# A change to a kernel

A Trainium2 kernel in raw Bass. Each change is traced through the code before it is run; then its result is given, and at the end why.

## The inputs

From the reference program:

~~~python
D_MODEL = 1024
BATCH = 1
SEQ = 256
DEPTH = 1
MIX_WIDTH = 512
N_BRANCH = 4
MLA_HEADS = 8
QK_NOPE = 64
QK_ROPE = 32
V_HEAD = 64
Q_LORA = 384
KV_LORA = 256
ROPE_THETA = 10000.0
Q_BLOCK = 128
POOL_WINDOWS = (2, 4, 8, 16)
POOL_GROUP = MIX_WIDTH // 4
SSD_HEADS = 8
SSD_HEADDIM = 64
SSD_GROUPS = 2
SSD_STATE = 64
SSD_CHUNK = 128
CONV_WIDTH = 4
SSD_XBC = SSD_HEADS * SSD_HEADDIM + 2 * SSD_GROUPS * SSD_STATE
LRU_BLOCKS = 8
LRU_BLOCK = MIX_WIDTH // LRU_BLOCKS
LRU_C = 8.0
D_FF = 4 * D_MODEL
PLE_DIM = 256
EPS = 1e-6
SPLIT_SIZES = (Q_LORA, KV_LORA, QK_ROPE,
               MIX_WIDTH,
               MIX_WIDTH, SSD_XBC, SSD_HEADS,
               MIX_WIDTH, MIX_WIDTH,
               N_BRANCH * D_MODEL)
IN_COLS = sum(SPLIT_SIZES)
DEPTH_2 = 2
HEAD_DIM = 64
N_HEADS = D_MODEL // HEAD_DIM
ATTN_WIDTH = N_HEADS * HEAD_DIM
ATTN_SCALE = HEAD_DIM ** -0.5
N_MIXERS = 4
ROW_CHUNK = 128
REL_BUCKETS = 32
REL_MAX_DIST = 2048
SB_CLIP = 60.0
NSA_KV_HEADS = 4
def setup_inputs(seed=0):
    out = dict(first_inputs(seed))
    for name, value in second_inputs(seed + 1).items():
        if name != "x":
            out[name + "_2"] = value
    return out
def setup_inputs(seed=0):
    import zlib
    import numpy as np
    out = dict(_drawn_inputs(seed))
    spreads = {}
    factors = {'q_norm': 8.0,
     'kv_norm': 2.879,
     'lru_b_a': 60.42,
     'lru_b_i': 30.833,
     'g_ple': 4.548,
     'rel_table_2': 6.982,
     'ln2_g_2': 8.77,
     'ln2_b_2': 11.67,
     'ssd_conv_b': 4.332}
    for name, (base, spread) in spreads.items():
        noise = np.random.default_rng([zlib.crc32(name.encode()), seed]).standard_normal(out[name].shape)
        drawn = base * np.exp(spread * noise) if base else spread * noise
        out[name] = jnp.asarray(drawn.astype(out[name].dtype))
    for name, factor in factors.items():
        out[name] = (out[name] * factor).astype(out[name].dtype)
    return out
~~~

## The kernel

This version passes the check below. Parts that the changes do not touch are left out, as marked.

~~~python
from contextlib import ExitStack
import numpy as np
import concourse.bass as bass
from concourse import mybir
F32 = mybir.dt.float32
BF16 = mybir.dt.bfloat16
F16 = mybir.dt.float16
I32 = mybir.dt.int32
ALU = mybir.AluOpType
ACT = mybir.ActivationFunctionType
AX = mybir.AxisListType
P = 128
S = 256
T = S // P
D = 1024
KD = D // P
MIX = 512
KM = MIX // P
# ... lines 19 to 29 left out
H2 = 16
# ... lines 31 to 34 left out
NEG = -1e30
W_POW, A_POW = 2.0 ** 8, 2.0 ** 3
SUM_POW = W_POW * A_POW
H_POW = 4.0
RING = 6
HALF = 2048
HIS = 4
FF0, DIL0, DOUT0, MOE0, SBI0, SBO0, MOE1 = 24, 43, 61, 63, 87, 93, 95
# ... lines 43 to 45 left out
def half_shapes(n):
# ... lines 47 to 52 left out
    cols = {0: 384, 1: 296, 4: 384, 6: 384}.get(n, 512)
# ... lines 54 to 70 left out
def constants():
# ... lines 72 to 97 left out
    relmask = np.where(rel, f(0), f(NEG)).astype(f)
# ... lines 99 to 103 left out
def build(nc, a, out):
    ctx = ExitStack()
    with ctx:
        sems = {}
        def sig(name):
            if name not in sems:
                sems[name] = ctx.enter_context(nc.semaphore(name))
            return sems[name]
        def sb(name, shape, dt=F32):
            return ctx.enter_context(nc.sbuf_tensor(name, shape, dt))
        w_ring = sb("w_ring", [P, RING, HALF])
        w_hi = sb("w_hi", [P, HIS, HALF // 2])
        x_tok = sb("x_tok", [P, T, D])
        x_norm = sb("x_norm", [P, T, D])
# ... lines 118 to 124 left out
        lru_w = sb("lru_w", [P, 2, KM, P])
        pool_w = sb("pool_w", [P, KM, P])
        ARENA = 24640
        arena = sb("arena", [P, ARENA])
        ps = ctx.enter_context(nc.psum_tensor("ps", [P, 8, 512], F32))
        ident, flip = mats[:, 0, :], mats[:, 1, :]
# ... lines 131 to 161 left out
        gbw = ln_gb[:, :, :].rearrange("p a n -> p (a n)")
# ... lines 163 to 197 left out
        pT = hilo(u_om[:, T * DE:2 * T * DE])
        pos_i = sb("pos_i", [P, T], I32)
# ... lines 200 to 210 stand in the diff
        a_head = sb("a_head", [P, MH])
        zc_mask = sb("zc_mask", [P, S])
        hid_hi, hid_lo = (half(u).rearrange("p (k s) -> p k s", s=S) for u in (arena[:, 0:4096], arena[:, 4096:8192]))
        hid_tmp = [arena[:, o:o + 1024] for o in (8192, 9216)]
        actw = actT[:, :, :].rearrange("p k s -> p (k s)")
        act16 = hilo(actw)
# ... lines 217 to 232 left out
        u_q2 = take(3 * KD * S)
        q2T = u_q2.rearrange("p (g c s) -> p g c s", g=3, c=KD)
        k2T = take(3 * KD * S).rearrange("p (g c s) -> p g c s", g=3, c=KD)
# ... lines 236 to 247 stand in the diff
        onehot = eT_dil[0:32, 16:400]
        sb_sets = tuple(arena[:, o:o + 768].rearrange("p (h s) -> p h s", h=2)
# ... lines 250 to 262 left out
        rel_dram = nc.dram_tensor("rel_rows_dram", [H2, 384], F32, kind="Internal").ap()
        block = ctx.enter_context(nc.Block())
        EVAC, _n = [], {"A": 0, "D": 0}
# ... lines 266 to 271 stand in the diff
        def staged(i, *stages):
            for stage, behind in stages:
                if 0 <= i - behind < H2 // 2:
                    stage(i - behind)
# ... lines 276 to 278 left out
        def _(sp):
# ... lines 280 to 282 left out
            def place_free(h, later=0):
                if h >= RING:
                    sp.wait_ge(sig("w_used"), h - RING + 1 + later)
            def halves(n, w, c0):
                k0 = 0
                for h in (2 * n, 2 * n + 1):
                    kn, c = HSHAPE[h]
                    place_free(h)
                    sp.dma_start(place(h), w[:, k0:k0 + kn, c0:c0 + c]).then_inc(sig(f"w_landed{h % RING}"), 16)
                    k0 += kn
            def latent(n):
                for h in (2 * n, 2 * n + 1):
                    k = slice(4 * (h % 2), 4 * (h % 2) + 4)
                    dst = place(h)
                    sp.dma_start(dst[:, :, 0:288], w_in[:, k, C_KV:C_KV + 288]).then_inc(sig(f"w_landed{h % RING}"), 16)
                    sp.dma_start(dst[:, :, 288:296], w_in[:, k, C_DT:C_DT + 8]).then_inc(sig(f"w_landed{h % RING}"), 16)
            sp.dma_start(x_norm[:, :, :], a["x"].rearrange("o (t p) d -> (o p) t d", p=P)).then_inc(sig("ld_x"), 16)
# ... lines 300 to 309 left out
            sp.dma_start(pool_w[:, :, :], a["w_pool"].rearrange("o g c d -> (o c) g d")).then_inc(sig("ld_pool"), 16)
# ... lines 311 to 341 left out
            sp.dma_start(relmask, a["c_relmask"].rearrange("p (g s) -> p g s", g=3)).then_inc(sig("ld_rel"), 16)
# ... lines 343 to 357 left out
            def dil_group(g):
                for s in range(6):
                    for i in range(2):
                        h = 2 * (DIL0 + s) + i
                        place_free(h, g * 12)
                        sp.dma_start(place(h), w[:, 4 * i:4 * i + 4, bass.ds(g * 3 * D + 512 * s, 512)])\
                            .then_inc(sig(f"w_landed{h % RING}"), 16)
            with sp.Fori(0, 3) as g:
                dil_group(g)
            def gb(m):
# ... lines 368 to 374 stand in the diff
                wg = a["exp_w_gate_2"][layer].rearrange("e (k p) n -> p e k n", p=P)
                wu = a["exp_w_up_2"][layer].rearrange("e (k p) n -> p e k n", p=P)
                wd = a["exp_w_down_2"][layer].rearrange("e (k p) n -> p e k n", p=P)
                def gate_up(j, b):
                    for i in range(2):
                        h = 2 * (n0 + b) + i
                        place_free(h, j * 6)
                        dst = place(h).rearrange("p (o k) n -> p o k n", o=1)
                        for c, w in ((slice(0, DE), wg), (slice(DE, 2 * DE), wu)):
                            sp.dma_start(dst[:, :, :, c], w[:, bass.ds(2 * j + b, 1), 4 * i:4 * i + 4, :])\
                                .then_inc(sig(f"w_landed{h % RING}"), 16)
                def down(j):
                    for i in range(2):
                        h = 2 * (n0 + 2) + i
                        place_free(h, j * 6)
                        sp.dma_start(place(h).rearrange("p (o k) n -> p o k n", o=1), wd[:, bass.ds(2 * j + i, 1), :, :])\
                            .then_inc(sig(f"w_landed{h % RING}"), 16)
                gate_up(0, 0)
                if gains is not None:
                    gb(gains)
                gate_up(0, 1)
                down(0)
                with sp.Fori(1, NE // 2) as j:
                    gate_up(j, 0)
                    gate_up(j, 1)
                    down(j)
# ... lines 401 to 420 left out
        def _(pool):
# ... lines 422 to 440 left out
            def full(norm, bias):
                pool.wait_ge(sig("xn0_ready"), norm)
                pool.wait_ge(sig("xn1_ready"), norm)
                for t in range(T):
                    ins = pool.tensor_tensor(x_tok[:, t, :], x_norm[:, t, :], ln_gb[:, 0, :], ALU.mult)
                if bias:
                    pool.drain()
                    for t in range(T):
                        ins = pool.tensor_tensor(x_tok[:, t, :], x_tok[:, t, :], ln_gb[:, 1, :], ALU.add)
                ins.then_inc(sig("x_full"), 1)
            pool.wait_ge(sig("ld_gb"), 16)
            full(5, False)
            pool.wait_ge(sig("bias_h"), 1)
# ... lines 454 to 468 stand in the diff
        @block.tensor
        def _(pe):
            def weights(h, later=0):
                pe.wait_ge(sig("w_lo"), h + 1 + later)
                return operands(h)
            def transposes(i, src, chunks, sem_name, first_bank=4):
                for k in range(chunks):
                    for t in range(T):
                        o = (k % 2) * 256 + t * P
                        ins = pe.transpose(ps[:, first_bank + k // 2, o:o + P], src[:, t, k * P:(k + 1) * P], ident)
# ... lines 479 to 485 stand in the diff
                    pe.wait_ge(sig("xp_dve"), 4 * i)
                if before is not None:
                    idle_turns(12, before)
                for t in range(T):
                    pe.wait_ge(sig(f"xn{t}_ready"), i + 1)
                    for k in range(KD):
                        o = (k % 2) * 256 + t * P
                        ins = pe.transpose(ps[:, 4 + k // 2, o:o + P], x_norm[:, t, k * P:(k + 1) * P], ident)
                        if t == T - 1:
                            ins.then_inc(sig("xp_pe"), 1)
            def act_ready(i, b):
                if i is not None:
                    pe.wait_ge(sig("xp_dve"), 4 * i + 2 + 2 * b)
            def gemm_tok(n, bank, cols, turn=None, first=False, aT=act16, later=0, ready=act_ready):
                for b in range(2):
                    ready(turn, b)
                    w_h, w_l = weights(2 * n + b, later)
                    for t in range(T):
                        hi, lo = slice(t * P, (t + 1) * P), slice(S + t * P, S + (t + 1) * P)
                        for k in range(4):
                            kk = 4 * b + k
                            for i, (u, v) in enumerate(((hi, w_h), (hi, w_l), (lo, w_h))):
                                ins = pe.matmul(ps[:, bank + t, 0:cols], aT[:, kk, u], v[:, k, :], start=(kk + i == 0),
                                                stop=(kk == KD - 1 and i == 2), skip_group_check=True)
                        if first and b and t == 0:
                            ins.then_inc(sig("first_tile"), 1)
                    ins.then_inc(sig("w_used"), 1)
            def gemm_T(n, bank, chunks, between=None):
                for b in range(2):
                    w_h, w_l = weights(2 * n + b)
                    for c in range(chunks):
                        o, cols = (c % 2) * S, slice(c * P, (c + 1) * P)
                        for k in range(4):
                            kk = 4 * b + k
                            for i, (v, u) in enumerate(((w_h, 0), (w_h, S), (w_l, 0))):
                                ins = pe.matmul(ps[:, bank + c // 2, o:o + S], v[:, k, cols], act16[:, kk, u:u + S],
                                                start=(kk + i + c % 2 == 0), stop=(kk == KD - 1 and i == 2),
                                                skip_group_check=True)
# ... lines 524 to 532 left out
            pe.transpose(ps[:, 0, 0:NPROW], prow[0:NPROW, 0:P], ident[0:NPROW, 0:NPROW]).then_inc(sig("params_T"), 1)
# ... lines 534 to 564 left out
            for b, k0, kn in ((0, 0, 2), (1, 2, 1)):
                w_h, w_l = weights(10 + b)
                for t in range(T):
                    hi, lo = slice(t * P, (t + 1) * P), slice(S + t * P, S + (t + 1) * P)
                    for h in range(2):
                        c = slice(h * 384, (h + 1) * 384)
                        for k in range(kn):
                            for i, (u, v) in enumerate(((hi, w_h), (hi, w_l), (lo, w_h))):
                                ins = pe.matmul(ps[:, 4 + 2 * t + h, 0:384], cT[:, k0 + k, u], v[:, k, c],
                                                start=(k0 + k + i == 0), stop=(k0 + k == 2 and i == 2),
                                                skip_group_check=True)
# ... lines 576 to 747 left out
            def split_T(n, aT, bank, ready, later=0):
                for b in range(2):
                    ready(b)
                    w_h, w_l = weights(2 * n + b, later)
                    for c in range(4):
                        for k in range(4):
                            kk = 4 * b + k
                            cols = slice(c * P, (c + 1) * P)
                            pe.matmul(ps[:, bank + c, :], w_h[:, k, cols], aT[:, kk, :], start=(kk == 0), stop=False,
                                      skip_group_check=True)
# ... lines 758 to 769 left out
            for i in range(8):
# ... lines 771 to 785 left out
                if i == 0:
                    pe.wait_ge(sig("ff1_out"), 8)
                    pe.wait_ge(sig("ld_rel"), 48)
                    pe.matmul(ps[0:H2, 5, 0:384], rel_tab, onehot, start=True, stop=True).then_inc(sig("rel_pe"), 1)
# ... lines 790 to 807 left out
            def qkv(n0, g, base, aT, ready):
                for s in range(6):
# ... lines 810 to 812 left out
                    else:
                        gemm_tok(n0 + s, (s % 2) * 4, 512, None, False, aT, g * 12)
            pe.wait_ge(sig("ple_gate"), 3)
            act_transposes(4)
            idle_turns(4, 0)
# ... lines 818 to 876 stand in the diff
                idle_turns(4, 0)
                pe.wait_ge(sig("xp_act"), 4 * turn + 4)
                pe.wait_ge(sig("xp_dve"), 4 * turn + 4)
# ... lines 880 to 904 left out
                def down(b, j, last=False):
                    pe.wait_ge(sig("moe_hT"), NE * layer + 1 + b + j * 2)
                    w_h, w_l = weights(2 * (n0 + 2) + b, j * 6)
                    for t in range(T):
                        for f in range(2):
                            c = slice(f * S + t * P, f * S + (t + 1) * P)
                            for u, v in ((hT_hi, w_h), (hT_hi, w_l), (hT_lo, w_h)):
                                for h in range(2):
                                    ins = pe.matmul(ps[:, 2 * t + h, :], u[:, b, c], v[:, f, h * 512:(h + 1) * 512],
                                                    start=False, stop=(last and f == 1 and u is hT_lo),
                                                    skip_group_check=True)
# ... lines 916 to 927 left out
                    down(1, j, last)
                pe.wait_ge(sig("aT_lo"), 4 * layer + 1)
# ... lines 930 to 943 stand in the diff
            def sb_scores(m):
                if m >= 2:
                    pe.wait_ge(sig("sb_zc"), m - 1)
                for j in range(2):
                    r, b = slice(64 * j, 64 * j + 64), 2 * (m % 2) + j
# ... lines 949 to 951 left out
            def sb_r(m):
# ... lines 953 to 955 left out
                for j in range(2):
                    pe.matmul(ps[:, 4 + j, 0:384], low, sb_l[m][:, j, :], start=True, stop=False,
                              skip_group_check=True)
                    ins = pe.matmul(ps[:, 4 + j, P:S], ones, sb_l[m][:, j, S:384], start=False, stop=True,
                                    skip_group_check=True)
# ... lines 961 to 972 left out
            for i in range(H2 // 2 + 6):
                if 1 <= i < 4:
                    idle_turns((8, 12, 8)[i - 1], 7)
                staged(i, (sb_pv, 6), (sb_scores, -1), (sb_r, 3))
            def sb_o_ready(_, b):
# ... lines 978 to 984 stand in the diff
                for k in (2 * b, 2 * b + 1):
                    dst, src = actT[:, k, :], ps[:, 4 + b, (k % 2) * S:(k % 2) * S + S]
                    if norm is None:
                        ins = copy(dst, src, pcols(gains, k) if gains else 1.0)
                    else:
                        c = NPROW + 16 * norm + k
                        ins = copy(dst, src, pcol[:, c:c + 1], pcol[:, c + 8:c + 9])
                    ins.then_inc(sig(done), 1)
        @block.scalar
        def _(act):
            def copy(dst, src, scale=1.0, bias=None):
                if bias is not None:
                    return act.activation(dst, src, ACT.Identity, scale=scale, bias=bias)
                return act.activation(dst, src, ACT.Copy, scale=scale)
            def hi(h, used=0, turns=0):
                kn, c = HSHAPE[h]
                act.wait_ge(sig(f"w_landed{h % RING}"), LANDED[h] + turns)
                if hi_free(h) > 0:
                    act.wait_ge(sig("w_used"), hi_free(h) + used)
                copy(hi16(h)[:, 0:kn * c], w_ring[:, h % RING, 0:kn * c], W_POW).then_inc(sig("w_hi"), 1)
# ... lines 1005 to 1009 left out
            def turned_high(i, gains):
                for k in range(KD):
                    if k % 2 == 0:
                        act.wait_ge(sig("xp_pe"), KD * i + k + 2)
                    ins = copy(act16[:, k, 0:S], ps[:, 4 + k // 2, (k % 2) * S:(k % 2) * S + S],
                               pcols(gains, k) if gains else A_POW)
                    if k % 2:
                        ins.then_inc(sig("xp_act"), 1)
# ... lines 1018 to 1020 left out
            copy(x_norm[:, 1, :], x_norm[:, 1, :], rstd[:, 1:2]).then_inc(sig("xn1_ready"), 1)
# ... lines 1022 to 1032 left out
            copy(cq, bank_pair(0, 384), 1.0 / SUM_POW).then_inc(sig("out_by_act"), 1)
# ... lines 1034 to 1036 left out
            copy(up, bank_pair(2, 512), 1.0 / SUM_POW).then_inc(sig("out_by_act"), 1)
# ... lines 1038 to 1089 left out
            def mla_exp(h):
# ... lines 1091 to 1093 left out
                act.activation(probs[:, P:384], probs[:, P:384], ACT.Exp, bias=mx[:, 1:2],
                               accum_out=den[:, d + 1:d + 2]).then_inc(sig("mla_exp"), 1)
# ... lines 1096 to 1102 left out
            def lru_sigmoid(i):
                act.wait_ge(sig("lru_pe"), i + 1)
                dst, bias = ((lru_r, "lru_b_a"), (lru_i, "lru_b_i"))[i]
                for c in range(KM):
                    ins = act.activation(dst[:, c, :], ps[:, 6 + c // 2, (c % 2) * S:(c % 2) * S + S], ACT.Sigmoid,
                                         bias=pcols(bias, c))
# ... lines 1109 to 1166 left out
            copy(bias_h, rel_spread[:, :, ::-1]).then_inc(sig("bias_h"), 1)
# ... lines 1168 to 1171 left out
            act.activation(x_norm[:, :, 0:512], ps[:, 4:6, :], ACT.Sigmoid, scale=1.0 / SUM_POW).then_inc(sig("ple_gate"), 1)
# ... lines 1173 to 1185 left out
            def qkv(n0, g, last, unsplit):
                for s in range(6):
                    act.wait_ge(sig("w_used"), 2 * (n0 + s + 1) + g * 12)
                    if s < 4:
                        d = (q2T, k2T)[s // 2][:, bass.ds(g, 1), 4 * (s % 2):4 * (s % 2) + 4, :]
                        copy(d.rearrange("p o c s -> p (o c) s"), banks(s)[1], (0.125 if s < 2 else 1.0) / SUM_POW)\
                            .then_inc(sig("qkv_low"), 1)
                    for h in (2 * (n0 + s) + 5, 2 * (n0 + s) + 6):
                        if not last or h + 12 * g < unsplit:
                            hi(h, g * 12, g * 32)
# ... lines 1196 to 1217 stand in the diff
                    hi(h, j * 6, j * LAND_BY[h])
                def next_split(b, j, last):
                    for h in (2 * b, 2 * b + 1):
                        if not last:
                            split(6 + h, j)
                        elif layer == 0:
                            hi(2 * SBI0 + h)
                for h in range(4):
                    split(h)
                turned(act, copy, turn, None, "xp_act", 0, 2 * layer)
                act.wait_ge(sig("xp_dve"), 4 * turn + 4)
                act.drain()
                for t in range(T):
                    copy(aT_hi[:, :, t * P:(t + 1) * P], actT[:, :, t * P:(t + 1) * P], A_POW).then_inc(sig("aT_hi"), 1)
                act.wait_ge(sig("logits"), layer + 1)
                act.activation(score, ps[:, 0, 0:T * NE], ACT.Exp, scale=-1.0).then_inc(sig("router_exp"), 1)
                def silu(b, j):
                    act.wait_ge(sig("w_used"), 2 * (n0 + b + 1) + j * 6)
                    act.activation(e_silu[:, b, :, :], ps[:, 4 + 2 * b:6 + 2 * b, 0:DE], ACT.Silu, scale=1.0 / SUM_POW)\
                        .then_inc(sig("moe_silu"), 1)
                def h_high(b, j):
                    act.wait_ge(sig("moe_hT_pe"), NE * layer + 1 + b + j * 2)
                    copy(hT_hi[:, b, :], ps[:, 4 + 2 * b, :]).then_inc(sig("moe_hT_hi"), 1)
                def pair(j, last):
                    silu(0, j)
                    split(4, j)
                    split(5, j)
                    h_high(0, j)
                    next_split(0, j, last)
                    silu(1, j)
                    h_high(1, j)
                    if not last:
                        next_split(1, j, last)
# ... lines 1251 to 1260 stand in the diff
            for h in (2, 3, 4):
                hi(2 * SBI0 + h)
            qkv(SBI0, 0, True, 2 * MOE1 - 1)
            def sb_exp(m):
                act.wait_ge(sig("sb_d"), m + 1)
                act.activation(sb_z[m], sb_z[m], ACT.Exp).then_inc(sig("sb_exp"), 1)
            def sb_high(m):
                act.wait_ge(sig("sb_pv"), m + 1)
                copy(act16[:, m, 0:S], ps[:, 6 + m % 2, 0:S], A_POW).then_inc(sig("sb_hi"), 1)
            for g in range(H2 // 4 + 2):
# ... lines 1271 to 1280 left out
                for m in new:
                    act.activation(sb_l[m], sb_l[m], ACT.Ln, bias=1.0).then_inc(sig("sb_ln"), 1)
# ... lines 1283 to 1289 stand in the diff
                if bias is not None:
                    return dve.tensor_scalar(dst, src, scale, bias, ALU.mult, ALU.add)
                return dve.tensor_scalar(dst, src, scale, None, ALU.mult)
            def lo(h, more=0):
                kn, c = HSHAPE[h]
                dve.wait_ge(sig("w_hi"), h + 1 + more)
                dve.scalar_tensor_tensor(out=lo16(h)[:, 0:kn * c], in0=w_ring[:, h % RING, 0:kn * c], scalar=W_POW,
                                         in1=hi16(h)[:, 0:kn * c], op0=ALU.mult, op1=ALU.subtract)\
                    .then_inc(sig("w_lo"), 1)
# ... lines 1299 to 1306 left out
            def turned_low(i, gains, pairs=range(KD // 2)):
                for m in pairs:
                    dve.wait_ge(sig("xp_act"), 4 * i + m + 1)
                    for k in (2 * m, 2 * m + 1):
                        ins = remainder(act16, k, 4 + m, pcols(gains, k) if gains else A_POW)
                    ins.then_inc(sig("xp_dve"), 1)
# ... lines 1313 to 1322 stand in the diff
                for t in range(T):
                    dve.tensor_tensor_reduce(junk[:, t, 0:cols], src[:, t, :], src[:, t, :], 1.0, 0.0, ALU.mult, ALU.add,
# ... lines 1325 to 1329 left out
            def scale_tile(n, t, mean=None):
# ... lines 1331 to 1336 left out
                ins.then_inc(sig(f"xn{t}_ready"), 1)
# ... lines 1338 to 1352 left out
            mean_square(x_norm, D, 0, junk).then_inc(sig("ms_ready"), 1)
            dve.wait_ge(sig("rstd_ready"), 1)
            scaled(x_norm[:, 0, :], x_norm[:, 0, :], rstd[:, 0:1]).then_inc(sig("xn0_ready"), 1)
# ... lines 1356 to 1698 left out
            def embedded(t, h):
                ts = slice(0, T) if t is None else slice(t, t + 1)
                xn, xt = (v[:, ts, 512 * h:512 * h + 512] for v in (x_norm, x_tok))
# ... lines 1702 to 1716 left out
            for _ in range(2):
                dve.engine_nop().then_inc(sig("qkv_out"), 1)
# ... lines 1719 to 1737 left out
                        if not last or h + 12 * g < unsplit:
                            lo(h, g * 12)
# ... lines 1740 to 1785 stand in the diff
                                         in1=ln_gb[:, 0, :], op0=ALU.subtract, op1=ALU.mult)
                dve.drain()
# ... lines 1788 to 1792 left out
            def layer_norm(m):
# ... lines 1794 to 1801 left out
                if not after_experts:
                    dve.wait_ge(sig("w_used"), 2 * (DOUT0, SBO0)[m // 2] + 2)
# ... lines 1804 to 1834 left out
            def experts(layer, n0, turn):
                turned(dve, scaled, turn, None, "xp_dve", 1, 2 * layer)
                dve.wait_ge(sig("xp_act"), 4 * turn + 4)
                dve.drain()
                for t in range(T):
                    c = slice(t * P, (t + 1) * P)
                    dve.wait_ge(sig("aT_hi"), 4 * layer + t + 1)
                    dve.scalar_tensor_tensor(out=aT_lo[:, :, c], in0=actT[:, :, c], scalar=A_POW, in1=aT_hi[:, :, c],
                                             op0=ALU.mult, op1=ALU.subtract).then_inc(sig("aT_lo"), 1)
# ... lines 1844 to 1906 left out
            def split(n0, r, j=0):
                lo(2 * n0 + r, j * 6)
# ... lines 1909 to 1918 stand in the diff
                dve.wait_ge(sig("aT_hi"), 3 + i)
                dve.scalar_tensor_tensor(out=sbq16[:, k, S:2 * S], in0=actT[:, k, :], scalar=A_POW,
                                         in1=sbq16[:, k, 0:S], op0=ALU.mult, op1=ALU.subtract)\
# ... lines 1922 to 1936 left out
            def sb_rest(m):
                dve.wait_ge(sig("sb_r"), m + 1)
                dve.tensor_tensor(sb_z[m], sb_z[m], ps[:, 4:6, 0:384], ALU.subtract).then_inc(sig("sb_d"), 1)
            def sb_low(m):
                dve.wait_ge(sig("sb_hi"), m + 1)
                dve.scalar_tensor_tensor(out=act16[:, m, S:2 * S], in0=ps[:, 6 + m % 2, 0:S], scalar=A_POW,
                                         in1=act16[:, m, 0:S], op0=ALU.mult, op1=ALU.subtract).then_inc(sig("sb_lo"), 1)
            for i in range(H2 // 2 + 7):
                staged(i, (sb_clip, 0), (sb_sp, 3), (sb_rest, 4), (sb_ln_in, 0), (sb_low, 7))
                if i == 8:
                    lo(2 * MOE1 - 1)
# ... lines 1948 to 1954 stand in the diff
              "rel_table_2", "router_w_2", "ln1_g_2", "ln1_b_2", "ln2_g_2", "ln2_b_2",
              "exp_w_gate_2", "exp_w_up_2", "exp_w_down_2", "dil_w_in_2", "dil_w_out_2", "sb_w_in_2",
# ... lines 1957 to 1977 left out
~~~

## The check

Each version is built for the chip and then run in the instruction-level simulator with its race detector on. The run must end, and the outputs must be finite and agree with the reference within bounds. A version can fail by a data race, a semaphore race, a deadlock, NaN or inf, wrong values, a read of memory that it has not written, or a refusal by the build. The simulator fills memory that was never written with NaN and refuses most reads of bytes that still belong to an earlier tile.

## Change 1, to the kernel above

~~~diff
--- before.py
+++ after.py
@@ -200,11 +200,11 @@
         router_w = sb("router_w", [P, KD, NE])
         bn_part = sb("bn_part", [P, T, 2, 6])
         bn_mv = sb("bn_mv", [P, T, 2])
-        mx4 = sb("mx4", [P, 4])
+        mx8 = sb("mx8", [P, 8])
         ms_part = sb("ms_part", [P, 2, T])
         pos_f = sb("pos_f", [P, T])
-        zero16 = sb("zero16", [P, 640], BF16)
-        den = sb("den", [P, 8])
+        zero16 = sb("zero16", [P, 512], BF16)
+        den = sb("den", [P, 16])
         sp_v, sp_a, sp_e = (sb(f"softplus_{n}", [P, 20]) for n in "vae")
         decays = sb("decays", [P, 8])
         decay8, neg_decay8 = decays[:, 0:4], decays[:, 4:8]
@@ -236,12 +236,19 @@
         v2 = take(3 * T * D).rearrange("p (g t n) -> p g t n", g=3, t=T)
         bias_h = take(H2 * S).rearrange("p (h s) -> p h s", h=H2)
         relmask = take(3 * S).rearrange("p (g s) -> p g s", g=3)
-        bm = gbw[:, 0:2 * 3 * S].rearrange("p (b g s) -> p b g s", b=2, g=3)
         eT_dil = take(1152)
-        e_two = ((actw[:, 0:384], actw[:, 384:1152]), (gbw[:, 1536:1920], actw[:, 1152:1920]))
-        eT_two = ((eT_dil[:, 0:384], eT_dil[:, 384:1152]),
-                  (pool_w[:, :, :].rearrange("p g n -> p (g n)")[:, 0:384],
-                   lru_w[:, :, :, :].rearrange("p i c n -> p (i c n)")[:, 0:768]))
+        xnw = x_norm[:, :, :].rearrange("p t n -> p (t n)")
+        lruw = lru_w[:, :, :, :].rearrange("p i c n -> p (i c n)")
+        poolw = pool_w[:, :, :].rearrange("p g n -> p (g n)")
+        DP = 2 * DOUT0 % RING
+        ring_back = [w_ring[:, DP + i, HALF // 2:HALF] for i in range(3)]
+        dil_e0 = ((xnw[:, 1536:1920], gbw[:, 1536:1920]), (eT_dil[:, 768:1152], poolw[:, 0:384]),
+                  (ring_back[2][:, 0:384], ring_back[2][:, 384:768]))
+        dil_e1 = ((xnw[:, 0:768], xnw[:, 768:1536]), (eT_dil[:, 0:768], lruw[:, 0:768]),
+                  (ring_back[0][:, 0:768], ring_back[1][:, 0:768]))
+        bm = [gbw[:, 768 * b:768 * b + 768].rearrange("p (g s) -> p g s", g=3) for b in range(2)]
+        bm.append(w_ring[:, DP:DP + 3, HALF - S:HALF])
+        dil_o = lruw[:, 768:1024]
         rel_row = eT_dil[0:H2, 400:784]
         rel_tab = eT_dil[0:32, 0:H2]
         rel_spread = v2.rearrange("p g t n -> p (g t n)")[:, 0:H2 * S].rearrange("p (h s) -> p h s", h=H2)
@@ -266,6 +273,9 @@
         for e in "ADAADDAD" + "A" * 8:
             _n[e] += 1
             EVAC.append((sig("out_by_act" if e == "A" else "out_by_dve"), _n[e]))
+        def dil_turned(m, i):
+            eng, n = (("act", 1), ("dve", 1), ("act", 2), ("dve", 2), ("dve", 3), ("act", 3))[i]
+            return sig("dil_eT_" + eng), 3 * m + n
         w_in = a["w_in"].rearrange("o (k p) n -> (o p) k n", p=P)
         def norm_count(n, t):
             return 3 + T * (n - 3) + t + 1
@@ -368,7 +378,7 @@
                 layer, name = m // 2, ("ln1", "ln2")[m % 2]
                 sp.wait_ge(sig("x_full"), m + 1)
                 if m == 0:
-                    sp.wait_ge(sig("dil_pT_pe"), H2)
+                    sp.wait_ge(sig("dil_pv"), KD)
                 sp.dma_start(ln_gb[:, 0, :], bcast(a[name + "_g_2"], D, layer * D)).then_inc(sig("ld_gb"), 16)
                 sp.dma_start(ln_gb[:, 1, :], bcast(a[name + "_b_2"], D, layer * D)).then_inc(sig("ld_gb"), 16)
             def experts(layer, n0, gains=None):
@@ -454,15 +464,17 @@
             pool.wait_ge(sig("ld_rel"), 16 * 3)
             pool.drain()
             for h in range(H2):
-                if h >= 2:
-                    pool.wait_ge(sig("dil_max"), h - 1)
-                pool.tensor_tensor(bm[:, h % 2, :, :], relmask, bias_h[:, h:h + 1, :].broadcast_to([P, 3, S]), ALU.add)\
+                if h == 2:
+                    pool.wait_ge(sig("w_lo"), 2 * DOUT0 + 3)
+                if h >= 3:
+                    pool.wait_ge(sig("dil_max"), 3 * ((h - 3) // 2) + 3)
+                pool.tensor_tensor(bm[h % 3], relmask, bias_h[:, h:h + 1, :].broadcast_to([P, 3, S]), ALU.add)\
                     .then_inc(sig("bm"), 1)
             for m in range(4):
                 rsqrt_tiles(6 + m)
                 if m < 3:
                     pool.wait_ge(sig("ld_gb"), 16 + 32 * (m + 1))
-                    full((7, 8, 9)[m], True)
+                    full((6, 7, 8)[m], True)
         def pcols(name, i):
             c = PROW[name] + i
             return pcol[:, c:c + 1]
@@ -479,7 +491,7 @@
                     ins.then_inc(sig(sem_name), 1)
             def idle_turns(n, bank):
                 for _ in range(n):
-                    pe.matmul(ps[:, bank, :], zero16[:, 0:P], zero16[:, P:640], start=True, stop=True)
+                    pe.matmul(ps[:, bank, :], zero16[:, 0:P], zero16[:, :], start=True, stop=True)
             def act_transposes(i, before=None):
                 if i:
                     pe.wait_ge(sig("xp_act"), 4 * i)
@@ -818,59 +830,77 @@
             with pe.Fori(0, 3) as g:
                 qkv(DIL0, g, 0, act16, lambda b: act_ready(4, b))
             pe.wait_ge(sig("qkv_out"), 20)
-            def dil_scores(h):
-                if h:
-                    pe.wait_ge(sig("dil_max"), h)
-                c, r = h // 2, slice(64 * (h % 2), 64 * (h % 2) + 64)
+            def dil_late(m):
+                if m:
+                    pe.wait_ge(sig("dil_max"), 3 * m - 1)
+                for j, g in ((0, 2), (1, 1), (0, 0), (1, 2), (0, 1), (1, 0)):
+                    r, o = slice(64 * j, 64 * j + 64), 768 * j + S * g
+                    if (j, g) == (1, 0):
+                        pe.wait_ge(sig("dil_shared"), m + 1)
+                    ins = pe.matmul(ps[:, 2 + o // 512, o % 512:o % 512 + S], q2T[r, g, m, P:S], k2T[r, g, m, :],
+                                    start=True, stop=True)
+                    if (j, g) == (0, 2):
+                        ins.then_inc(sig("dil_shared"), 1)
+                ins.then_inc(sig("dil_late"), 1)
+            def dil_early(m):
+                if m:
+                    pe.wait_ge(sig("dil_max"), 3 * m)
                 for g in range(3):
-                    pe.matmul(ps[:, 0, g * P:(g + 1) * P], q2T[r, g, c, 0:P], k2T[r, g, c, 0:P], start=True, stop=True)
-                for g in range(3):
-                    o = (g % 2) * S
-                    ins = pe.matmul(ps[:, 1 + g // 2, o:o + S], q2T[r, g, c, P:S], k2T[r, g, c, :], start=True, stop=True)
-                ins.then_inc(sig("dil_scores"), 1)
-            def dil_turn(h):
-                pe.wait_ge(sig("dil_exp"), h + 1)
-                if h == 0:
-                    pe.wait_ge(sig("xp_act"), 20)
-                else:
-                    pe.wait_ge(sig("dil_pT_act"), h)
-                    pe.wait_ge(sig("dil_pT_dve"), h)
-                for j in range(9):
-                    b, o = (3, j * P) if j < 3 else (4 + (j - 3) // 4, ((j - 3) % 4) * P)
-                    e = e_two[h % 2][0][:, j * P:(j + 1) * P] if j < 3 else e_two[h % 2][1][:, (j - 3) * P:(j - 2) * P]
-                    ins = pe.transpose(ps[:, b, o:o + P], e, ident)
-                ins.then_inc(sig("dil_pT_pe"), 1)
-            def dil_out(h):
-                eT0, eT1 = eT_two[h % 2]
-                pe.wait_ge(sig("dil_pT_act"), h + 1)
-                pe.wait_ge(sig("dil_pT_dve"), h + 1)
-                if h >= 2:
-                    pe.wait_ge(sig("dil_o"), h - 1)
-                cols = slice(64 * h, 64 * h + 64)
-                for g in range(3):
-                    pe.matmul(ps[:, 6 + h % 2, 0:64], eT0[:, g * P:(g + 1) * P], v2[:, g, 0, cols],
-                              start=(g == 0), stop=(g == 2))
+                    for j in range(2):
+                        r = slice(64 * j, 64 * j + 64)
+                        ins = pe.matmul(ps[:, j, g * P:(g + 1) * P], q2T[r, g, m, 0:P], k2T[r, g, m, 0:P],
+                                        start=True, stop=True)
+                ins.then_inc(sig("dil_early"), 1)
+            def dil_turn(m, i):
+                j, r = i // 3, i % 3
+                pe.wait_ge(sig("dil_exp"), 4 * m + 1 + j + (2 if r == 0 else 0))
+                if i >= 2:
+                    pe.wait_ge(*dil_turned(m, i - 2))
+                elif m:
+                    pe.wait_ge(*dil_turned(m - 1, i + 4))
+                e = dil_e0[m % 3][j] if r == 0 else dil_e1[m % 3][j][:, 384 * (r - 1):384 * r]
+                for k in range(3):
+                    ins = pe.transpose(ps[:, 5 + i % 2, k * P:(k + 1) * P], e[:, k * P:(k + 1) * P], ident)
+                ins.then_inc(sig("dil_turn"), 1)
+            def heads(m):
+                return [(j, slice(64 * j, 64 * j + 64), slice(64 * (2 * m + j), 64 * (2 * m + j) + 64)) for j in range(2)]
+            def dil_spread(m):
+                pe.wait_ge(sig("dil_den"), m + 1)
+                if m:
+                    pe.wait_ge(sig("dil_rc"), m)
+                for t in range(T):
+                    for j, r, _ in heads(m):
+                        c = 8 * (m % 2) + 4 + (2 if t == 0 else 0) + j
+                        ins = pe.matmul(ps[r, 7, S + t * P:S + (t + 1) * P], den[:, c:c + 1].broadcast_to([P, 64]), ident,
+                                        start=(t == 0), stop=(t == 1), skip_group_check=True)
+                ins.then_inc(sig("dil_r"), 1)
+            def dil_pv(m):
+                pe.wait_ge(*dil_turned(m, 4))
+                pe.wait_ge(*dil_turned(m, 5))
+                if m:
+                    pe.wait_ge(sig("dil_o"), m)
                 for g in range(3):
                     for kt in range(2):
-                        o = g * S + kt * P
-                        ins = pe.matmul(ps[:, 6 + h % 2, 64:128], eT1[:, o:o + P], v2[:, g, kt, cols],
-                                        start=(g + kt == 0), stop=(g + kt == 3))
+                        for j, r, c in heads(m):
+                            o = g * S + kt * P
+                            pe.matmul(ps[r, 7, P:S], v2[:, g, kt, c], dil_e1[m % 3][j][:, o:o + P],
+                                      start=(g + kt == 0), stop=(g + kt == 3), skip_group_check=True)
+                    for j, r, c in heads(m):
+                        ins = pe.matmul(ps[r, 7, 0:P], v2[:, g, 0, c], dil_e0[m % 3][j][:, g * P:(g + 1) * P],
+                                        start=False, stop=(g == 2), skip_group_check=True)
                 ins.then_inc(sig("dil_pv"), 1)
-            dil_scores(0)
-            for h in range(H2):
-                if h < 2:
+            for i in range(KD + 2):
+                if i < 2:
                     idle_turns(8, 7)
-                if h + 1 < H2:
-                    dil_scores(h + 1)
-                if h < 2:
+                staged(i, (dil_late, 0))
+                if i < 2:
                     idle_turns(6, 7)
-                dil_turn(h)
-                if h:
-                    dil_out(h - 1)
-            dil_out(H2 - 1)
-            act_transposes(5, 0)
-            idle_turns(4, 0)
-            gemm_tok(DOUT0, 0, 512, 5)
+                staged(i, (lambda m: dil_turn(m, 5), 2), (lambda m: dil_turn(m, 0), 1), (dil_early, 0),
+                       (lambda m: dil_turn(m, 1), 1), (lambda m: dil_turn(m, 2), 1), (dil_spread, 1), (dil_pv, 2),
+                       (lambda m: dil_turn(m, 3), 1), (lambda m: dil_turn(m, 4), 1))
+            def dil_o_ready(_, b):
+                pe.wait_ge(sig("dil_lo"), KD // 2 * (b + 1))
+            gemm_tok(DOUT0, 0, 512, ready=dil_o_ready)
             gemm_tok(DOUT0 + 1, 2, 512, None, True)
             def experts(layer, n0, turn):
                 act_transposes(turn, 4)
@@ -930,14 +960,14 @@
                 gate_up(0, 0, 0)
                 pe.wait_ge(sig("router_exp"), layer + 1)
                 for b in range(4):
-                    pe.matmul(ps[:, b, :], zero16[:, 0:P], zero16[:, P:640], start=True, stop=False,
+                    pe.matmul(ps[:, b, :], zero16[:, 0:P], zero16[:, :], start=True, stop=False,
                               skip_group_check=True)
                 pe.wait_ge(sig("aT_lo"), 4 * layer + 2)
                 with pe.Fori(0, NE // 2 - 1) as j:
                     pair(j, False)
                 pair(NE // 2 - 1, True)
-            experts(0, MOE0, 6)
-            act_transposes(7, 4)
+            experts(0, MOE0, 5)
+            act_transposes(6, 4)
             idle_turns(8, 0)
             qkv(SBI0, 0, 18, sbq16, lambda b: pe.wait_ge(sig("aT_lo"), 3 + b))
             pe.wait_ge(sig("qkv_out"), 26)
@@ -978,7 +1008,7 @@
                 pe.wait_ge(sig("sb_lo"), KD // 2 * (b + 1))
             gemm_tok(SBO0, 0, 512, ready=sb_o_ready)
             gemm_tok(SBO0 + 1, 2, 512, None, True)
-            experts(1, MOE1, 8)
+            experts(1, MOE1, 7)
         def turned(eng, copy, i, gains, done, first, norm=None):
             for b in range(first, KD // 2, 2):
                 eng.wait_ge(sig("xp_pe"), KD * i + 2 * b + 2)
@@ -1196,22 +1226,30 @@
             with act.Fori(0, 2) as g:
                 qkv(DIL0, g, False, 0)
             qkv(DIL0, 2, True, 2 * MOE0 - 1)
-            def dil_exp(h):
-                act.wait_ge(sig("dil_max"), h + 1)
-                d = 2 * (h % 2)
-                (e0, e1), m = e_two[h % 2], mx4[:, d:d + 2]
-                act.activation(e0, e0, ACT.Exp, bias=m[:, 0:1], accum_out=den[:, d:d + 1])
-                act.activation(e1, e1, ACT.Exp, bias=m[:, 1:2], accum_out=den[:, d + 1:d + 2])\
-                    .then_inc(sig("dil_exp"), 1)
-            dil_exp(0)
-            for h in range(H2):
-                if h + 1 < H2:
-                    dil_exp(h + 1)
-                act.wait_ge(sig("dil_pT_pe"), h + 1)
-                copy(eT_two[h % 2][0], ps[:, 3, 0:384]).then_inc(sig("dil_pT_act"), 1)
-                if h == 3:
+            def dil_exp(m, t, j):
+                act.wait_ge(sig("dil_max"), 3 * m + (3 if t == 0 else 1 + j))
+                e, c = (dil_e0, dil_e1)[t][m % 3][j], (2 if t == 0 else 0) + j
+                act.activation(e, e, ACT.Exp, bias=mx8[:, 4 * (m % 2) + c:4 * (m % 2) + c + 1],
+                               accum_out=den[:, 8 * (m % 2) + c:8 * (m % 2) + c + 1]).then_inc(sig("dil_exp"), 1)
+            def dil_back(m, i):
+                act.wait_ge(sig("dil_turn"), 6 * m + i + 1)
+                j, r = i // 3, i % 3
+                e = dil_e0[m % 3][j] if r == 0 else dil_e1[m % 3][j][:, 384 * (r - 1):384 * r]
+                copy(e, ps[:, 5 + i % 2, 0:384]).then_inc(sig("dil_eT_act"), 1)
+            def dil_spread(m):
+                act.wait_ge(sig("dil_r"), m + 1)
+                if m:
+                    act.wait_ge(sig("dil_lo"), m)
+                copy(dil_o, ps[:, 7, S:2 * S]).then_inc(sig("dil_rc"), 1)
+            def dil_high(m):
+                act.wait_ge(sig("dil_o"), m + 1)
+                copy(act16[:, m, 0:S], dil_o, A_POW).then_inc(sig("dil_hi"), 1)
+            for i in range(KD + 2):
+                staged(i, (dil_spread, 2), (lambda m: dil_exp(m, 1, 0), 0), (lambda m: dil_back(m, 2), 1),
+                       (lambda m: dil_exp(m, 1, 1), 0), (lambda m: dil_exp(m, 0, 0), 0), (lambda m: dil_exp(m, 0, 1), 0),
+                       (dil_high, 2), (lambda m: dil_back(m, 5), 1), (lambda m: dil_back(m, 0), 0))
+                if i == KD:
                     hi(2 * MOE0 - 1)
-            turned_high(5, None)
             def experts(layer, n0, turn):
                 def split(r, j=0):
                     h = 2 * n0 + r
@@ -1251,10 +1289,9 @@
                 with act.Fori(0, NE // 2 - 1) as j:
                     pair(j, False)
                 pair(NE // 2 - 1, True)
-            act.wait_ge(sig("dil_pv"), H2)
-            experts(0, MOE0, 6)
-            turned(act, copy, 7, None, "xp_act", 0, 1)
-            act.wait_ge(sig("xp_dve"), 4 * 7 + 4)
+            experts(0, MOE0, 5)
+            turned(act, copy, 6, None, "xp_act", 0, 1)
+            act.wait_ge(sig("xp_dve"), 4 * 6 + 4)
             act.drain()
             for k in (0, KD // 2):
                 copy(sbq16[:, k:k + 4, 0:S], actT[:, k:k + 4, :], A_POW).then_inc(sig("aT_hi"), 1)
@@ -1283,7 +1320,7 @@
                 if g == 2:
                     hi(2 * MOE1 - 1)
             sb_high(H2 // 2 - 1)
-            experts(1, MOE1, 8)
+            experts(1, MOE1, 7)
         @block.vector
         def _(dve):
             def scaled(dst, src, scale, bias=None):
@@ -1313,10 +1350,6 @@
             def banks(s):
                 v = ps[:, 4 * (s % 2):4 * (s % 2) + 4, :]
                 return v[:, :, 0:S], v[:, :, S:2 * S]
-            def both_tiles():
-                dve.drain()
-                for t in range(T):
-                    dve.engine_nop().then_inc(sig(f"xn{t}_ready"), 1)
             def bank_pair(g, cols, o=0):
                 return ps[:, (g % 2) * 2:(g % 2) * 2 + 2, o:o + cols]
             def mean_square(src, cols, i, junk):
@@ -1740,46 +1773,54 @@
             with dve.Fori(0, 2) as g:
                 qkv(DIL0, g, False, 0)
             qkv(DIL0, 2, True, 2 * MOE0 - 1)
-            def dil_max(h):
-                dve.wait_ge(sig("dil_scores"), h + 1)
+            def dil_sum(m, t, j):
+                h, c = 2 * m + j, 4 * (m % 2) + (2 if t == 0 else 0) + j
                 dve.wait_ge(sig("bm"), h + 1)
-                if h >= 2:
-                    dve.wait_ge(sig("dil_pT_pe"), h - 1)
-                (e0, e1), m = e_two[h % 2], mx4[:, 2 * (h % 2):2 * (h % 2) + 2]
-                dve.tensor_tensor_reduce(e0.rearrange("p (g s) -> p g s", g=3),
-                                         ps[:, 0, 0:384].rearrange("p (g s) -> p g s", g=3), bm[:, h % 2, :, P:S],
-                                         1.0, -3e38, ALU.add, ALU.max, m[:, 0:1])
-                dve.tensor_tensor_reduce(e1, ps[:, 1:3, :].rearrange("p b n -> p (b n)")[:, 0:768],
-                                         bm[:, h % 2, :, :].rearrange("p g s -> p (g s)"),
-                                         1.0, -3e38, ALU.add, ALU.max, m[:, 1:2])
-                dve.drain()
-                dve.tensor_scalar(m, m, -1.0, None, ALU.mult).then_inc(sig("dil_max"), 1)
-            def dil_o(h):
-                d = 2 * (h % 2)
-                dve.wait_ge(sig("dil_pv"), h + 1)
-                for t in range(T):
-                    ins = scaled(x_norm[:, t, 64 * h:64 * h + 64], ps[:, 6 + h % 2, 64 * t:64 * t + 64],
-                                 den[:, 4 + d + t:5 + d + t])
-                ins.then_inc(sig("dil_o"), 1)
+                if t:
+                    late = ps[:, 2:5, :].rearrange("p b n -> p (b n)")[:, 768 * j:768 * j + 768]
+                    dve.tensor_tensor_reduce(dil_e1[m % 3][j].rearrange("p (g s) -> p g s", g=3),
+                                             late.rearrange("p (g s) -> p g s", g=3), bm[h % 3], 1.0, -3e38, ALU.add,
+                                             ALU.max, mx8[:, c:c + 1])
+                else:
+                    dve.tensor_tensor_reduce(dil_e0[m % 3][j].rearrange("p (g s) -> p g s", g=3),
+                                             ps[:, j, 0:384].rearrange("p (g s) -> p g s", g=3), bm[h % 3][:, :, P:S],
+                                             1.0, -3e38, ALU.add, ALU.max, mx8[:, c:c + 1])
+                return c
+            def dil_negated(c, n):
+                dve.drain()
+                dve.tensor_scalar(mx8[:, c:c + n], mx8[:, c:c + n], -1.0, None, ALU.mult).then_inc(sig("dil_max"), 1)
+            def dil_max_late(m, j):
+                dve.wait_ge(sig("dil_late"), m + 1)
+                dil_negated(dil_sum(m, 1, j), 1)
+            def dil_max_early(m):
+                dve.wait_ge(sig("dil_early"), m + 1)
+                c = dil_sum(m, 0, 0)
+                dil_sum(m, 0, 1)
+                dil_negated(c, 2)
+            def dil_back(m, i):
+                dve.wait_ge(sig("dil_turn"), 6 * m + i + 1)
+                j, r = i // 3, i % 3
+                e = dil_e0[m % 3][j] if r == 0 else dil_e1[m % 3][j][:, 384 * (r - 1):384 * r]
+                dve.tensor_copy(e, ps[:, 5 + i % 2, 0:384]).then_inc(sig("dil_eT_dve"), 1)
+            def dil_den(m):
+                dve.wait_ge(sig("dil_exp"), 4 * m + 4)
+                d = 8 * (m % 2)
+                dve.reciprocal(den[:, d + 4:d + 8], den[:, d:d + 4]).then_inc(sig("dil_den"), 1)
+            def dil_scaled(m):
+                dve.wait_ge(sig("dil_rc"), m + 1)
+                dve.wait_ge(sig("dil_pv"), m + 1)
+                dve.tensor_tensor(dil_o, ps[:, 7, 0:S], dil_o, ALU.mult).then_inc(sig("dil_o"), 1)
+            def dil_low(m):
+                dve.wait_ge(sig("dil_hi"), m + 1)
+                dve.scalar_tensor_tensor(out=act16[:, m, S:2 * S], in0=dil_o, scalar=A_POW, in1=act16[:, m, 0:S],
+                                         op0=ALU.mult, op1=ALU.subtract).then_inc(sig("dil_lo"), 1)
             dve.wait_ge(sig("x_full"), 1)
-            dil_max(0)
-            for h in range(H2):
-                if h + 1 < H2:
-                    dil_max(h + 1)
-                dve.wait_ge(sig("dil_pT_pe"), h + 1)
-                dve.tensor_copy(eT_two[h % 2][1], ps[:, 4:6, :].rearrange("p b n -> p (b n)")[:, 0:768])\
-                    .then_inc(sig("dil_pT_dve"), 1)
-                d = 2 * (h % 2)
-                dve.drain()
-                dve.reciprocal(den[:, 4 + d:6 + d], den[:, d:d + 2])
-                if h:
-                    dil_o(h - 1)
-                if h == 3:
+            for i in range(KD + 2):
+                staged(i, (lambda m: dil_max_late(m, 0), 0), (dil_den, 1), (lambda m: dil_max_late(m, 1), 0),
+                       (lambda m: dil_back(m, 1), 1), (dil_max_early, 0),
+                       (dil_scaled, 2), (lambda m: dil_back(m, 3), 1), (lambda m: dil_back(m, 4), 1), (dil_low, 2))
+                if i == KD:
                     lo(2 * MOE0 - 1)
-            dve.drain()
-            dil_o(H2 - 1)
-            both_tiles()
-            turned_low(5, None)
             def last_tile(t):
                 dve.wait_ge(sig("ld_gb"), 16 + 32 * 4)
                 dve.scalar_tensor_tensor(out=x_norm[:, t, :], in0=x_tok[:, t, :], scalar=bn_mv[:, t, 0:1],
@@ -1909,10 +1950,10 @@
             split(MOE0, 0)
             split(MOE0, 1)
             layer_norm(0)
-            experts(0, MOE0, 6)
+            experts(0, MOE0, 5)
             layer_norm(1)
-            turned(dve, scaled, 7, None, "xp_dve", 1, 1)
-            dve.wait_ge(sig("xp_act"), 4 * 7 + 4)
+            turned(dve, scaled, 6, None, "xp_dve", 1, 1)
+            dve.wait_ge(sig("xp_act"), 4 * 6 + 4)
             dve.drain()
             for i in range(2):
                 k = slice(4 * i, 4 * i + 4)
@@ -1948,7 +1989,7 @@
             split(MOE1, 0)
             split(MOE1, 1)
             layer_norm(2)
-            experts(1, MOE1, 8)
+            experts(1, MOE1, 7)
             layer_norm(3)
 _SHAPES_IN = ("x", "p", "positions", "w_in", "w_uq", "w_ukv", "w_pool", "g_final",
               "lru_w_a", "lru_w_i", "w_branch", "w_out", "w_ff1", "w_ff2", "w_ple_gate", "w_ple",
~~~

### Trace

1. Hunks in order.
- Buffers: `mx4` becomes `mx8` [P, 8], `zero16` shrinks to 512 columns, `den` grows to 16.
- Aliases: `dil_e0`, `dil_e1`, three `bm`, `dil_o` laid over `x_norm`, `ln_gb`, `eT_dil`, `pool_w`, `lru_w` and back halves of `w_ring`.
- `dil_turned` maps turn i to `dil_eT_act` or `dil_eT_dve`.
- `gb(0)` waits `dil_pv >= 8`.
- Pool: new `w_lo` and `dil_max` waits; `full` counts 6, 7, 8.
- Zero matmuls read `zero16[:, :]`.
- PE: head pairs m = 0..7; banks 0-1 early scores, 2-4 late scores, 5-6 transposes, 7 output and spread; `act_transposes(5)` removed, later turns renumbered.
- ACT: `dil_exp`, `dil_back`, `dil_spread`, `dil_high`; `turned_high(5)` and the `dil_pv` wait removed.
- DVE: sums, `dil_den`, `dil_scaled`, `dil_low`; `both_tiles` and `turned_low(5)` removed.

2. Aliases. DP = 122 % 6 = 2, so slots 2, 3, 4, holding halves 122, 123, 124. `ring_back[i]` is columns 1024:2048; the e tiles use 1024:1792 and `bm[2]` uses 1792:2048, disjoint. `xnw` 0:1920, `gbw` 0:1536 plus 1536:1920, `lruw` 0:768 plus 768:1024 are disjoint too. Do these writes destroy the DOUT weights? Pool waits `w_lo >= 125` before h = 2, that is after `lo(124)` has read the fp32 slot. DVE's own writes of `dil_e*[2]` start at m = 2 behind `bm >= 5`, which follows that wait. The definition of `lo16` is left out, so whether the low halves avoid columns 1024:2048 cannot be read. The next DMA into slot 2 (half 128) waits `w_used >= 123`, given by `gemm_tok(DOUT0)` after all `dil_pv`.

3. Count of `dil_max`: three per pair, late j0 = 3m+1, late j1 = 3m+2, early = 3m+3. `dil_late(m)` waits 3m-1, late j1 of m-1, freeing banks 2-4. `dil_early(m)` waits 3m, freeing banks 0-1. ACT waits 3m+1, 3m+2, 3m+3. Pool at h = 3 waits 3 (`bm[0]`, head 0, pair 0), h = 4 waits 3 (head 1), h = 5 waits 6, h = 15 waits 21 (head 12, pair 6). Each matches the last reader.

4. Count of `dil_exp`: order (1,0), (1,1), (0,0), (0,1) gives 4m+1..4m+4. `dil_turn` waits 4m+3 for i = 0, 4m+1 for i = 1, 2, 4m+4 for i = 3, 4m+2 for i = 4, 5, as needed. ACT issues `dil_back` 0, 2, 5 per pair and DVE 1, 3, 4, which fits the table in `dil_turned`. Bank `5 + i % 2` is reused after `dil_turned(m, i - 2)`, or (m-1, 4) and (m-1, 5).

5. Row tiles in one bank. The Trainium skill, page PSUM — Partial Sum Buffer, states that different row tiles may not write one bank at once. Offsets 768j + 256g give: (0,2) bank 3, (1,1) bank 4, (0,0) and (0,1) bank 2, (1,2) bank 4, (1,0) bank 3. Only bank 3 is shared, and (1,0) waits `dil_shared >= m + 1`. In `dil_early` row tile j owns bank j. `start=True` on a neighbour clears bits only, and nothing accumulates there.

6. Deadlock? PE trip i: late(i), turn(i-2,5), turn(i-1,0), early(i), turn(i-1,1), turn(i-1,2), spread(i-1), pv(i-2), turn(i-1,3), turn(i-1,4). ACT trip 0 ends on back(0,0), needing PE trip 1's turn(0,0), which needs late(1) (`dil_max >= 2`) and `dil_exp >= 3`, both from trip 0. PE turn(0,2) needs that copy; turn(0,3) needs DVE back(0,1), issued before DVE's back(0,3). In trip 2, ACT's spread(0) needs `dil_r` from PE trip 1; PE's spread(1) needs `dil_rc >= 1`; pv(0) needs back(0,5), at the end of ACT trip 1, fed by PE trip 2's turn(0,5), issued earlier. ACT's high(0) needs DVE scaled(0), behind back(1,1) and early(2), both fed before pv(0). DVE low(0) needs high(0), and ACT spread(1) in trip 3 needs low(0). No cycle forms; trip 9 runs only the behind-2 stages.

7. Reuse of e tiles, period 3. DVE late(m) overwrites `dil_e1[m % 3]`, read by pv(m-3) in PE trip m-1. It waits `dil_late >= m + 1`, incremented by a matmul of trip m; matmuls complete in program order according to the Trainium skill, page TensorE: Matmul & The Clock Gate. The copy back over `e` waits `dil_turn`, after its transposes read it.

8. `mx8` and `den`, period 2. DVE late(m) writes the `mx8` columns read by exp(m-2); `dil_den(m-2)` in DVE trip m-1 waited for those. Exp(m) writes `den` columns read by `dil_den(m-2)`, which precedes the `dil_max` it waits on, with drains between. The reciprocal of m overwrites columns read by spread(m-2) in PE trip m-1. The preceding DVE wait `dil_late >= m + 2` covers it for m up to 6; for m = 7 the waits of trip 7 (`dil_late >= 8`) cover spread(5) of PE trip 6.

9. Bank 7. Three engines now use it: PE writes 256:512 (spread) and 0:256 (pv), ACT reads 256:512, DVE reads 0:256. The same PSUM page says two engines collide in one bank and quadrant even at disjoint columns, reads included, so each pair needs an order.
- ACT spread(m-1) against PE spread(m): `dil_rc >= m`. PE pv(m-1) follows spread(m) in trip m+1, so it is after that read too.
- ACT spread(m) is in ACT trip m+2 and waits `dil_r >= m + 1` (PE trip m+1) and `dil_lo >= m`. Low(m-1) follows scaled(m-1), which waited `dil_pv >= m`, so pv(m-1) and DVE's read are done.
- PE pv(m) in trip m+2 follows spread(m+1), which waited `dil_rc >= m + 1`. For m = 7 there is no spread(8).
- DVE scaled(m-2), DVE trip m, against PE spread(m), PE trip m+1: spread waits `dil_den >= m + 1`, issued in DVE trip m+1, after scaled(m-2). Scaled(m-1) waits pv(m-1), after spread(m). Ordered.

10. The last pair. PE trip 9 runs turn(7,5), then pv(7), with waits `dil_turned(7,4)`, `dil_turned(7,5)`, `dil_o >= 7`. Does one cover ACT spread(7), first in ACT trip 9? `dil_turned(7,5)` is `dil_eT_act >= 24`, from back(7,5), which has behind 1 and stands in ACT trip 8, before spread(7). `dil_turned(7,4)` and `dil_o >= 7` (scaled(6), `dil_rc >= 7`) come from DVE trip 8. `dil_rc >= 8` is never awaited by PE. So pv(7) starts once back(7,5) ends, while ACT goes on to back(0-behind, none) and then spread(7), whose waits `dil_r >= 8` and `dil_lo >= 7` are met by trip 8. PE writes columns 0:256 of bank 7 while ACT reads 256:512 on all partitions, with nothing between them.

11. Start of the loop. `idle_turns(.., 7)` in trips 0 and 1 precede spread(0), the first use. In bank 7, pv's first matmul per head has `start=True`, clearing that head's quadrants, so the `start=False` write to 0:P overwrites at g = 0 and then adds. Spread does likewise for t = 1. `stop=(g + kt == 3)` falls on the last matmul.

12. Renumbering. One `act_transposes`, eight `xp_pe`, four each of `xp_act` and `xp_dve`, and one `xn_ready` go; turns 5, 6, 7 and `full` 6, 7, 8 drop by one consistently. `act16[:, m]` holds 128 channels by 256 tokens, read after `dil_lo >= 4` and 8. The stride-0 stationary operand from `den` is new; the Trainium skill does not say whether it is refused. The `zero16` memset is left out.

13. Weighing. Counts, deadlock and values close on the printed lines. The open finding is step 10: pv(7) against ACT's read of bank 7, unordered and both released by the same copy, so overlap is likely on every run. Behind it rank the unseen `lo16` layout and the broadcast operand. The forecast is a PSUM bank conflict, reported as a data race, provided the detector guards by bank.

Verdict before the run: it fails with a data race (chance of passing: 36 in 100).

### Result

The version failed with a data race.

~~~text
PsumBankConflict: PSUM bank conflict (core 0): PE WRITE(ps) and the earlier Activation READ(ps) both use PSUM bank 7, partitions 0-31, and nothing orders them: the earlier instruction is Activation instruction #352 and engine PE is only synchronized with Activation instructions through #350.
Prior Instruction I-6950 : ACT Activation wait:S[dil_lo]>=7 out=[dt.float32@lru_w_set+768:[[1024, 128], [1, 256]]] in=[dt.float32@ps_set+3840:[[4096, 128], [1, 256]], 0, 1, 0] func=ActivationFunctionType.Copy  update:S[dil_rc]++1
Current Instruction I-4517 :  PE Matmult wait:S[dil_o]>=7 out=[dt.float32@ps_set+3712:[[4096, 64], [1, 128]]] in=[dt.float32@arena_set+23296:[[24640, 128], [1, 128]], dt.float32@arena_set+13184:[[24640, 128], [1, 64]]] start_tensor_calc=True stop_tensor_calc=False tile_size=(128, 64) tile_position=(0, 0) 
~~~

## Trying a fix

Step 10 found this fault. The blocked access, I-4517, is the first matmul of `dil_pv(7)`, which writes bank 7 after `dil_o >= 7`; the earlier I-6950, Activation #352, is ACT's `dil_spread(7)` after `dil_lo >= 7`. PE knows ACT only through #350. `dil_pv` has to await `dil_rc >= m + 1`.

~~~diff
--- before.py
+++ after.py
@@ -876,4 +876,5 @@
                 ins.then_inc(sig("dil_r"), 1)
             def dil_pv(m):
+                pe.wait_ge(sig("dil_rc"), m + 1)
                 pe.wait_ge(*dil_turned(m, 4))
                 pe.wait_ge(*dil_turned(m, 5))
~~~

For m below 7 the new wait repeats that of `dil_spread(m + 1)`; only m = 7 gains an order. No cycle forms: ACT's `dil_spread(7)` needs `dil_r >= 8` from PE trip 8 and `dil_lo >= 7`, fed by `dil_pv(6)`, and neither needs `dil_pv(7)`. The remaining risk is a fault hidden behind this one: the left-out `lo16` layout, the later renumbered turns, or a reuse in the experts. Chance of passing: 77 in 100.

The patched version passed the check.

The pass confirms that the order missing before `dil_pv(7)` was the failure, and that no second fault hid behind it in the check; the patched version was not run on a chip. The patch cures the fault. For m = 0 to 6 the wait repeats one already met by `dil_spread(m + 1)`; what it gives up is the last pair's overlap of `dil_pv(7)` with ACT's spread copy, which was the fault itself.

## Why change 1 failed

The rule is in the Trainium skill, page PSUM — Partial Sum Buffer: two engines that access one bank and quadrant at the same time collide, even at disjoint columns. On a chip an overlap raises `PSUM_COLLISION` and can hand the reader wrong data.

Before the change PE wrote bank 7 in that loop only as the output of odd heads and, for the first two heads, by `idle_turns`, and ACT's loop over the heads read bank 3 alone, so no ACT read of bank 7 in that loop needed an order against PE.

The trace in hindsight. The forecast of the trace was right, and step 10 decided it. It was wrong that ACT goes from back(7,5) straight to spread(7): `hi(2 * MOE0 - 1)` at `i == KD` stands between them. Step 13's "both released by the same copy" overlooks it too, but that copy does not order the pair.

Step 9 closed PE's spread(m) against DVE's scaled(m-2) by the wait `dil_den >= m + 1`, whose increment is on a compute instruction "issued in DVE trip m+1, after scaled(m-2)". Its conclusion holds, and `dil_low(m - 2)` also stands between the two on DVE and waits `dil_hi >= m - 1`, which ACT gives only after `dil_o >= m - 1`. The patched version adds no wait there and passes.

Step 6 puts back(0,5) at the end of ACT trip 1, but back(1,0) stands after it. The conclusion holds, because PE's turn(1,0), which feeds that copy, comes before spread(1) and pv(0) in PE trip 2.

Step 11's "`stop=(g + kt == 3)` falls on the last matmul" holds for columns P:S only; the last matmul of `dil_pv` is the 0:P write with `stop=(g == 2)`. Steps 2 and 12 rested on left-out lines (`lo16`, the `zero16` memset). The patched version keeps those and the broadcast operand from `den`, which settles all three doubts for the build and simulator only.

To carry over. When a software-pipelined loop shares one PSUM bank between engines and a stage is ordered only by a wait that belongs to the next pair's stage, run the last trip by hand, where that next stage is absent. Check the order per bank and quadrant, not per column range.
